# A change to a kernel

A Trainium2 kernel in Tile for eight cores. Each change is traced through the code before it is run; then its result is given, and at the end why.

## The reference

~~~python
import jax, jax.numpy as jnp
from jax import lax
import numpy as np
D_MODEL = 2048
BATCH = 1
SEQ = 256
DEPTH = 1
PLE_DIM = 256
CONV_WIDTH = D_MODEL // 2
CONV_K = 3
HG_DK = 128
HG_DV = 128
HG_HEADS = (D_MODEL // 2) // HG_DV
CHUNK = 32
D_FF = ((8 * D_MODEL // 3 + 127) // 128) * 128
LN_EPS = 1e-5
RMS_EPS = 1e-6
ALPHA = (2.0 * DEPTH) ** 0.25
BETA = (8.0 * DEPTH) ** -0.25
MIX_SIZES = (CONV_WIDTH,) * 3 + (HG_HEADS * HG_DK,) * 2 + (HG_HEADS * HG_DV,) * 2 + (D_MODEL,) * 2
MIX_COLS = sum(MIX_SIZES)
kernel_name = "hybrid_conv_hgrn2_macaron_deepnorm"
def _split_points():
    return [int(s) for s in np.cumsum(MIX_SIZES)[:-1]]
def layer_norm(x, g, b):
    xf = x.astype(jnp.float32)
    mu = xf.mean(-1, keepdims=True)
    var = jnp.square(xf - mu).mean(-1, keepdims=True)
    y = (xf - mu) * lax.rsqrt(var + LN_EPS) * g.astype(jnp.float32) + b.astype(jnp.float32)
    return y.astype(x.dtype)
def swiglu(x, w_in, w_out):
    a, u = jnp.split(x @ w_in, 2, axis=-1)
    return (jax.nn.silu(a) * u) @ w_out
def causal_dwconv(u, w):
    return lax.conv_general_dilated(
        u, w[:, None, :].astype(u.dtype), window_strides=(1,), padding=[(CONV_K - 1, 0)],
        dimension_numbers=("NWC", "WIO", "NWC"), feature_group_count=u.shape[-1])
def short_conv_mixer(b_gate, c_gate, h, w_conv):
    return b_gate * causal_dwconv(c_gate * h, w_conv)
def chunked_gla(q, k, v, logf):
    bsz, s, h, dk = q.shape
    dv = v.shape[-1]
    n = s // CHUNK
    def to_chunks(t):
        return t.reshape(bsz, n, CHUNK, h, t.shape[-1]).transpose(1, 0, 3, 2, 4)
    qc, kc, vc, gc = to_chunks(q), to_chunks(k), to_chunks(v), to_chunks(logf)
    causal = jnp.tril(jnp.ones((CHUNK, CHUNK), dtype=bool))[:, :, None]
    def step(state, inp):
        qb, kb, vb, gb = inp
        cum = jnp.cumsum(gb, axis=2)
        o_inter = jnp.einsum('bhck,bhkv->bhcv', qb * jnp.exp(cum), state)
        diff = cum[:, :, :, None, :] - cum[:, :, None, :, :]
        decay = jnp.exp(jnp.where(causal, diff, -jnp.inf))
        scores = jnp.einsum('bhtk,bhsk,bhtsk->bhts', qb, kb, decay)
        o_intra = jnp.einsum('bhts,bhsv->bhtv', scores, vb)
        last = cum[:, :, -1:, :]
        new_state = (jnp.exp(last[:, :, 0, :])[..., None] * state
                     + jnp.einsum('bhsk,bhsv->bhkv', kb * jnp.exp(last - cum), vb))
        return new_state, o_inter + o_intra
    s0 = jnp.zeros((bsz, h, dk, dv), jnp.float32)
    _, o = lax.scan(step, s0, (qc, kc, vc, gc))
    return o.transpose(1, 0, 3, 2, 4).reshape(bsz, s, h, dv)
def hgrn2_mixer(q_raw, f_raw, i_in, g_raw, lower_bound, norm_w):
    bsz, s, _ = q_raw.shape
    f32 = jnp.float32
    q = jax.nn.silu(q_raw.astype(f32)).reshape(bsz, s, HG_HEADS, HG_DK)
    lb = lower_bound.reshape(HG_HEADS, HG_DK)
    f = lb + (1.0 - lb) * jax.nn.sigmoid(f_raw.astype(f32)).reshape(bsz, s, HG_HEADS, HG_DK)
    k = 1.0 - f
    v = i_in.astype(f32).reshape(bsz, s, HG_HEADS, HG_DV)
    o = chunked_gla(q, k, v, jnp.log(f))
    o = o * lax.rsqrt(jnp.mean(jnp.square(o), -1, keepdims=True) + RMS_EPS) * norm_w.astype(f32)
    o = o * jax.nn.silu(g_raw.astype(f32).reshape(bsz, s, HG_HEADS, HG_DV))
    return o.reshape(bsz, s, HG_HEADS * HG_DV).astype(q_raw.dtype)
def setup_float32(seed: int = 0) -> dict:
    key = jax.random.key(0)
    ks = jax.random.split(key, 18)
    nrm = lambda k, shape, scale: jax.random.normal(k, shape, jnp.float32) * scale
    L = DEPTH
    return {
        "x": nrm(ks[0], (BATCH, SEQ, D_MODEL), 1.0),
        "p": nrm(ks[1], (L, BATCH, SEQ, PLE_DIM), 1.0),
        "ln_g": 1.0 + nrm(ks[2], (L, 4, D_MODEL), 0.02),
        "ln_b": nrm(ks[3], (L, 4, D_MODEL), 0.02),
        "ffn1_w_in": nrm(ks[4], (L, D_MODEL, 2 * D_FF), D_MODEL ** -0.5),
        "ffn1_w_out": nrm(ks[5], (L, D_FF, D_MODEL), BETA * D_FF ** -0.5),
        "mix_w_in": nrm(ks[6], (L, D_MODEL, MIX_COLS), D_MODEL ** -0.5),
        "conv_w": nrm(ks[7], (L, CONV_K, CONV_WIDTH), CONV_K ** -0.5),
        "hg_lower_bound": nrm(ks[8], (L + 1, HG_HEADS * HG_DK), 0.1),
        "hg_norm_w": 1.0 + nrm(ks[9], (L, HG_DV), 0.02),
        "branch_w_conv": nrm(ks[10], (L, CONV_WIDTH, D_MODEL), BETA * CONV_WIDTH ** -0.5),
        "branch_w_hgrn": nrm(ks[11], (L, HG_HEADS * HG_DV, D_MODEL), BETA * (HG_HEADS * HG_DV) ** -0.5),
        "mix_w_out": nrm(ks[12], (L, D_MODEL, D_MODEL), BETA * D_MODEL ** -0.5),
        "ffn2_w_in": nrm(ks[13], (L, D_MODEL, 2 * D_FF), D_MODEL ** -0.5),
        "ffn2_w_out": nrm(ks[14], (L, D_FF, D_MODEL), BETA * D_FF ** -0.5),
        "ple_w_gate": nrm(ks[15], (L, D_MODEL, D_MODEL), D_MODEL ** -0.5),
        "ple_w_proj": nrm(ks[16], (L, PLE_DIM, D_MODEL), BETA * PLE_DIM ** -0.5),
    }
def reference_float32(x, p, ln_g, ln_b, ffn1_w_in, ffn1_w_out, mix_w_in, conv_w, hg_lower_bound,
              hg_norm_w, branch_w_conv, branch_w_hgrn, mix_w_out, ffn2_w_in, ffn2_w_out,
              ple_w_gate, ple_w_proj):
    lower_bounds = jnp.cumsum(jax.nn.softmax(hg_lower_bound.astype(jnp.float32), axis=0), axis=0)
    splits = _split_points()
    for i in range(DEPTH):
        x = layer_norm(ALPHA * x + 0.5 * swiglu(x, ffn1_w_in[i], ffn1_w_out[i]), ln_g[i, 0], ln_b[i, 0])
        z = x @ mix_w_in[i]
        b_gate, c_gate, h_conv, q_raw, f_raw, i_in, g_raw, gate_conv, gate_hgrn = jnp.split(z, splits, axis=-1)
        y_conv = short_conv_mixer(b_gate, c_gate, h_conv, conv_w[i])
        y_hgrn = hgrn2_mixer(q_raw, f_raw, i_in, g_raw, lower_bounds[i], hg_norm_w[i])
        merged = (jax.nn.sigmoid(gate_conv) * (y_conv @ branch_w_conv[i])
                  + jax.nn.sigmoid(gate_hgrn) * (y_hgrn @ branch_w_hgrn[i]))
        x = layer_norm(ALPHA * x + merged @ mix_w_out[i], ln_g[i, 1], ln_b[i, 1])
        x = layer_norm(ALPHA * x + 0.5 * swiglu(x, ffn2_w_in[i], ffn2_w_out[i]), ln_g[i, 2], ln_b[i, 2])
        ple = jax.nn.sigmoid(x @ ple_w_gate[i]) * (p[i] @ ple_w_proj[i])
        x = layer_norm(ALPHA * x + ple, ln_g[i, 3], ln_b[i, 3])
    return x
_drawn_inputs = setup_float32
def setup_float32(seed=0):
    import zlib
    import numpy as np
    out = dict(_drawn_inputs(seed))
    spreads = {}
    factors = {'hg_lower_bound': 8.0, 'hg_norm_w': 8.0}
    for name, (base, spread) in spreads.items():
        noise = np.random.default_rng([zlib.crc32(name.encode()), seed]).standard_normal(out[name].shape)
        drawn = base * np.exp(spread * noise) if base else spread * noise
        out[name] = __import__('jax').numpy.asarray(drawn.astype(out[name].dtype))
    for name, factor in factors.items():
        out[name] = (out[name] * factor).astype(out[name].dtype)
    return out
def setup_inputs():
    return {k: jnp.asarray(v).astype(jnp.bfloat16) for k, v in setup_float32(0).items()}
def reference(**inputs):
    out = reference_float32(**{k: v.astype(jnp.float32) for k, v in inputs.items()})
    return jax.tree.map(lambda v: v.astype(jnp.bfloat16), out)
~~~

## The kernel

This version passes the check below. Parts that the changes do not touch are left out, as marked.

~~~python
import numpy as np
import ml_dtypes
from concourse import mybir
import concourse.bass as bass
from concourse.kernels.custom_comms import mesh
S8 = ("core_a", "core_b", "hbm")
RG = [list(range(8))]
BF = mybir.dt.bfloat16
I32 = mybir.dt.int32
F32 = mybir.dt.float32
ACT = mybir.ActivationFunctionType
ALU = mybir.AluOpType
AX = mybir.AxisListType.X
ET = mybir.EngineType
ALPHA = 2.0 ** 0.25
LN_EPS = 1e-5
RMS_EPS = 1e-6
FF = 688
KT = [128, 128, 128, 128, 128, 48]
def input_shard_spec():
    return {
        "ffn1_w_out": (None, S8, None),
        "ffn2_w_out": (None, S8, None),
        "conv_w": (None, None, S8),
        "hg_lower_bound": (None, S8),
        "branch_w_conv": (None, None, S8),
        "branch_w_hgrn": (None, None, S8),
        "mix_w_out": (None, S8, None),
        "ple_w_gate": (None, None, S8),
        "ple_w_proj": (None, None, S8),
    }
def _levels():
    s = np.arange(128)[:, None]
    t = np.arange(128)[None, :]
    out = np.full((128, 128), -1.0, np.float32)
    for l in range(7):
        m = 64 >> l
        out[(s // (2 * m) == t // (2 * m)) & ((s // m) % 2 == 0) & ((t // m) % 2 == 1)] = l
    out[s == t] = 7
    return out
def kernel(tc, ins, outs):
    nc = tc.nc
    PE, V, A, G, SP = nc.tensor, nc.vector, nc.scalar, nc.gpsimd, nc.sync
# ... lines 44 to 50 left out
    with tc.sbuf_pool(name="wts", bufs=1) as wp, tc.sbuf_pool(name="acts", bufs=1) as ap, \
# ... lines 52 to 54 left out
        def bank(n, dt=F32):
            return pp.tile([128, 512 if dt == F32 else 1024], dt, name=f"bank{n}", tag=f"bank{n}")
        issued = []
        window = [1600000]
        def wload(out, in_, nbytes):
            i = SP.dma_start(out=out, in_=in_)
            acc = 0
            for prev, n in reversed(issued):
                acc += n
                if acc + nbytes > window[0]:
                    tc.add_manual_dep(i.ins, prev.ins.name, sync_dep, reason="load window")
                    break
            issued.append((i, nbytes))
        x_d = ins["x"][0]
        xraw = [ap.tile([128, 2048], BF, name=f"xraw{h}", tag=f"xraw{h}") for h in range(2)]
        for c in range(2):
            wload(xraw[0][:, c * 1024:(c + 1) * 1024], x_d[0:128, c * 1024:(c + 1) * 1024], 128 * 2048)
        ident = ap.tile([128, 128], BF, name="ident")
        A.dma_start(out=ident[:], in_=ident_d[:, :])
        onesr = ap.tile([128, 128], BF, name="onesr")
        V.memset(onesr[:], 1.0 / 128.0)
        wins = [wp.tile([128, 1408], BF, name=f"win{k}") for k in range(16)]
        for t in wins:
            V.memset(t[:, 1392:1408], 0.0)
        wtail = wp.tile([128, 2048], BF, name="wtail")
        V.memset(wtail[:], 0.0)
        hTs = [ap.tile([128, 6, 128], BF, name=f"hT{h}") for h in range(2)]
        for t in hTs:
            V.memset(t[64:128, 5, :], 0.0)
        masks = ap.tile([128, 8, 128], BF, name="masks")
        lev = wk.tile([128, 128], BF, name="lev", tag="SX")
        A.dma_start(out=lev[:], in_=levels_d[:, :])
        for l in range(8):
            G.tensor_scalar(masks[:, l, :], lev[:], float(l), None, op0=ALU.is_equal)
        raws = [ap.tile([64, 128], BF, name=f"raw_{key}") for key in ("ln_g", "ln_b")]
        craw = ap.tile([6, 128], BF, name="craw")
        praw = ap.tile([128, 2, 256], BF, name="praw")
        def load_small():
            for key, raw in zip(("ln_g", "ln_b"), raws):
                wload(raw[:], ins[key][0].rearrange("l (j p) -> (l j) p", p=128), 20000)
            wload(craw[0:3, :], ins["conv_w"][0], 10000)
            wload(craw[3:5, :], ins["hg_lower_bound"][:, :], 10000)
            wload(craw[5:6, :], ins["hg_norm_w"][:, :], 10000)
        def load_small2():
            wload(praw[:], ins["p"][0, 0].rearrange("(h t) c -> t h c", h=2), 128 * 1024)
        def load_ffn(n, otags, mid=None):
# ... lines 101 to 115 left out
            for k in range(6):
                t = wtail if k == 5 else wp.tile([128, 2048], BF, name=f"wout{n}_{k}", tag=otags[k])
# ... lines 118 to 124 left out
        def load_mix():
# ... lines 126 to 128 left out
            for nm, lo, hi in (("hg", 3, 7), ("cv", 0, 3), ("gt", 0, 2)):
                ts = []
                for k in range(16):
                    if k % 4 == 0:
                        c = 128 * (hi - lo) if nm != "gt" else 512
                        t = wp.tile([128, 4, c], BF, name=f"mix_{nm}{k // 4}", tag=f"mix_{nm}{k // 4}")
# ... lines 135 to 145 left out
        def load_rows(key, nk, cols, tag):
            per = 2048 // cols
            ts = []
            for i in range((nk + per - 1) // per):
                n = min(per, nk)
                t = wp.tile([128, n, cols], BF, name=f"w_{key}{i}", tag=tag[i])
                if n > 1:
                    for c in range(0, n, n // 2):
                        r0 = (i * per + c) * 128
                        wload(t[:, c:c + n // 2], ins[key][0, r0:r0 + n * 64, :].rearrange("(k p) n -> p k n", p=128), n * 64 * cols * 2)
                else:
                    for c in range(0, cols, cols // 2):
                        wload(t[:, 0, c:c + cols // 2], ins[key][0, i * 128:(i + 1) * 128, c:c + cols // 2], 64 * cols * 2)
                ts += [t[:, k, :] for k in range(n)]
            return ts
        def mm(dst, lhsT, rhs, start, stop):
            PE.matmul(dst, lhsT, rhs, start=start, stop=stop)
        def a2a(h, send, recv):
            mesh.tile_mesh_alltoall_device(tc, recv, send, replica_groups=RG, stream=f"s{h}")
        def allgather(h, dst, mine, pat="R p f -> S p R f"):
            mesh.tile_mesh_allgather_device(tc, dst, mine, pat, replica_groups=RG, stream=f"s{h}")
        def gather_many(stream, pairs, order=None):
            with tc.collective(replica_groups=RG, shared_outs=[d for d, _ in pairs], sems=len(pairs), stream=stream) as cc:
                incs = [cc.remote_dma_broadcast_einops(d, m, remote_sem=sem, repeat="R p f -> S p R f")
                        for (d, m), sem in zip(pairs, cc.sems)]
                for n in order or range(len(pairs)):
                    cc.wait_inc(cc.sems[n], incs[n], acquire=[pairs[n][0]])
        def ffn_k(h, banks, k, x, ms=range(11)):
            for m in ms:
                bk = banks[m // 4]
                mm(bk[:, (m % 4) * 128:(m % 4 + 1) * 128], wins[k][:, m * 128:(m + 1) * 128], x(k),
                   k == 0 and m % 4 == 0, k == 15 and m in (3, 7, 10))
        def ffn_end(h, banks, k0, x, hook=None):
            for ms in (range(0, 4), range(4, 8), range(8, 11)):
                for k in range(k0, 16):
                    ffn_k(h, banks, k, x, ms)
                if ms[0] == 0 and hook is not None:
                    hook()
        def ffn_act(h, banks, hook=None, early=False):
            hT = hTs[h]
            sa = w1.tile([128, 6, 128], F32, name="sa", tag="D")
            v3 = lambda t: t.rearrange("p (a b) -> p a b", b=128)
            A.activation(sa[:, 0:4, :].rearrange("p a b -> p (a b)"), banks[0][:], ACT.Silu)
            def first():
                V.tensor_mul(hT[0:64, 0:3, :], sa[0:64, 0:3, :], v3(banks[1][64:128, 128:512]))
                V.tensor_mul(hT[64:128, 0:2, :], sa[64:128, 0:2, :], v3(banks[1][0:64, 256:512]))
            if early:
                first()
            A.activation(sa[:, 4, :], banks[1][:, 0:128], ACT.Silu)
            A.activation(sa[0:64, 5, :], banks[1][0:64, 128:256], ACT.Silu)
            if not early:
                first()
            if hook is not None:
                hook()
            V.tensor_mul(hT[0:64, 3:6, :], sa[0:64, 3:6, :], v3(banks[2][64:128, 0:384]))
            V.tensor_mul(hT[64:128, 2:5, :], sa[64:128, 2:5, :], v3(banks[2][0:64, 0:384]))
        def down_q(h, q, send, lhs, rhs, nk, engs, bn, scale=None):
            b = bank(bn)
            for k in range(nk):
                for j in range(4):
                    mm(b[:, j * 128:(j + 1) * 128], lhs(k, q * 4 + j), rhs(k), k == 0 and j == 0, k == nk - 1 and j == 3)
            dst = send[:, :, q * 4:(q + 1) * 4, :].rearrange("p s j t -> p j s t")
            src = b[:].rearrange("p (j s t) -> p j s t", j=4, s=8)
            if engs[q] == "v":
                if scale is None:
                    V.tensor_copy(dst, src)
                else:
                    V.tensor_scalar(dst, src, scale, None, op0=ALU.mult)
            else:
                A.activation(dst, src, ACT.Copy, scale=1.0 if scale is None else scale)
        def ffn_down_q(h, q, send, w, engs, bn):
            down_q(h, q, send, lambda k, j: w[1][k][:, j * 128:(j + 1) * 128], lambda k: hTs[h][:, k, :], 6, engs, bn)
        def down_pairs(send, w, bns, hook=None):
            db = [bank(n) for n in bns]
            k01, k25 = (0, 1), (2, 3, 4, 5)
            for n, (q, ks) in enumerate(((0, k01), (1, k01), (2, k01), (3, k01), (0, k25), (1, k25), (2, k25), (3, k25))):
                for k in ks:
                    for j in range(4):
                        mm(db[q][:, j * 128:(j + 1) * 128], w[1][k][:, (q * 4 + j) * 128:(q * 4 + j + 1) * 128], hTs[1][:, k, :],
                           k == 0 and j == 0, k == 5 and j == 3)
                if n == 2 and hook is not None:
                    hook()
                if 5 in ks:
                    dst = send[:, :, q * 4:(q + 1) * 4, :].rearrange("p s j t -> p j s t")
                    src = db[q][:].rearrange("p (j s t) -> p j s t", j=4, s=8)
                    if q < 3:
                        A.copy(dst, src)
                    else:
                        V.tensor_copy(dst[:, 0:2], src[:, 0:2])
                        A.copy(dst[:, 2:4], src[:, 2:4])
        recvs = [ap.tile([128, 8, 256], BF, name=f"recv{h}") for h in range(2)]
        xalls = [ap.tile([128, 8, 256], BF, name=f"xall{h}") for h in range(2)]
        yalls = [ap.tile([128, 8, 256], BF, name=f"yall{h}", tag=f"yall{h}") for h in range(0)]
        def new_send():
            return wk.tile([128, 8, 16, 16], BF, name="send", tag="send")
        def rs(h, send):
            a2a(h, send[:].rearrange("p s j t -> p s (j t)"), recvs[h][:])
        def ln_sum(h, pe=None):
            if pe is not None:
                r0 = bank(pe)[:, 0:256]
                for r in range(8):
                    mm(r0, ident[:], recvs[h][:, r, :], r == 0, r == 7)
                return r0
            rv = recvs[h][:].rearrange("p r f -> p (r f)")
            r2 = w1.tile([128, 1024], BF, name="r2", tag="r2")
            V.tensor_add(r2[:], rv[:, 0:1024], rv[:, 1024:2048])
            r1 = w1.tile([128, 512], BF, name="r1", tag="SM")
            V.tensor_add(r1[:], r2[:, 0:512], r2[:, 512:1024])
            r0 = w1.tile([128, 256], F32, name="r0")
            V.tensor_add(r0[:], r1[:, 0:256], r1[:, 256:512])
            return r0[:]
        def ln_y(r0, scale, axh):
            y = wk.tile([128, 2, 256], F32, name="y")
            V.scalar_tensor_tensor(y[:, 0, :], r0, scale, axh[:].rearrange("p j t -> p (j t)"), op0=ALU.mult, op1=ALU.add)
            return y
        def ln_stats(h, y, act=False):
            st = wk.tile([128, 2, 16], F32, name="st")
            yr = y[:].rearrange("p a (j t) -> p a t j", j=16)
            if act:
                A.activation(y[:, 1, :], y[:, 0, :], ACT.Square)
                V.tensor_reduce(st[:, 0, :], yr[:, 0], op=ALU.add, axis=AX)
                V.tensor_reduce(st[:, 1, :], yr[:, 1], op=ALU.add, axis=AX)
            else:
                V.tensor_mul(y[:, 1, :], y[:, 0, :], y[:, 0, :])
                V.tensor_reduce(st[:], yr, op=ALU.add, axis=AX)
            return st
        def ln_mm(st, bn):
            b = bank(bn)
            PE.matmul(b[:, 0:32], onesd[:], st[:].rearrange("p a t -> p (a t)"), start=True, stop=True)
            return b
        bc = lambda v: v.unsqueeze(1).to_broadcast([128, 16, 16])
        bj = lambda v: v.unsqueeze(2).to_broadcast([128, 16, 16])
        def ln_head(y, b):
            s2 = wk.tile([128, 4, 16], F32, name="s2")
            mean, v_, r_, t_ = (s2[:, i, :] for i in range(4))
            V.tensor_copy(mean, b[:, 0:16])
            V.scalar_tensor_tensor(t_, b[:, 0:16], -1.0, mean, op0=ALU.mult, op1=ALU.mult)
            V.tensor_add(v_, b[:, 16:32], t_)
            A.activation(r_, v_, ACT.Abs_reciprocal_sqrt, bias=epsl[:])
            return mean, r_
        def ln_mid(y, mr, li):
            yn = wk.tile([128, 16, 16], F32, name="yn")
            V.tensor_sub(yn[:], y[:, 0, :].rearrange("p (j t) -> p j t", j=16), bc(mr[0]))
            V.tensor_mul(yn[:], yn[:], bj(lng[:, li, :]))
            return yn
        def ln_tail(yn, mr, li):
            V.tensor_mul(yn[:], yn[:], bc(mr[1]))
            yb = wk.tile([128, 16, 16], BF, name="yb")
            dst = yb[:].rearrange("p t j -> p j t") if li == 2 else yb[:]
            V.tensor_tensor(dst, yn[:], bj(lnb[:, li, :]), op=ALU.add)
            return yb
        def ln_apply(h, y, b, li):
            mr = ln_head(y, b)
            yn = ln_mid(y, mr, li)
            return ln_tail(yn, mr, li), yn
        def ln_resid(h, yn, li):
            a = ap.tile([128, 16, 16], F32, name=f"ax{li}_{h}", tag=f"axn{h}{li % 2}")
            V.scalar_tensor_tensor(a[:], yn[:], ALPHA, bj(lnba[:, li, :]), op0=ALU.mult, op1=ALU.add)
            return a
        def ln_finish(h, y, b, li):
            yb, yn = ln_apply(h, y, b, li)
            allgather(h, xalls[h][:], yb[:].rearrange("p j t -> p (j t)"))
            return ln_resid(h, yn, li) if li < 2 else None
        xf = [lambda j, h=h: xalls[h][:, :, j * 16:(j + 1) * 16] for h in range(2)]
        ffn1 = load_ffn(1, [f"wout{k}" for k in range(5)])
        def warm(n, bn):
            b = bank(bn)
            for _ in range(n):
                PE.matmul(b[:, 0:128], onesr[:], onesr[:], start=True, stop=True)
        warm(28, 5)
        xT = [ap.tile([128, 16, 128], BF, name=f"xT{h}", tag=f"yall{h}") for h in range(2)]
        def x_transpose(h):
            for q in range(2):
                b = bank(6 + q, BF)
                for j in range(8):
                    PE.transpose(b[:, j * 128:(j + 1) * 128], xraw[h][:, (q * 8 + j) * 128:(q * 8 + j + 1) * 128], ident[:])
                dst = xT[h][:, q * 8:(q + 1) * 8, :].rearrange("p a b -> p (a b)")
                (V.tensor_copy if q == 0 else A.copy)(dst, b[:])
# ... lines 324 to 326 left out
        sends = [new_send(), None]
        def down_ko(send, w, k, dbk):
            for j in range(16):
                mm(dbk[j // 4][:, (j % 4) * 128:(j % 4 + 1) * 128], w[1][k][:, j * 128:(j + 1) * 128], hTs[0][:, k, :],
                   k == 0 and j % 4 == 0, k == 5 and j % 4 == 3)
        BK = (2, 3, 5, 7, 9, 12, 14)
# ... lines 333 to 353 left out
        cst = ap.tile([128, 8], F32, name="cst")
        lng = ap.tile([128, 4, 16], F32, name="lng")
        lnb = ap.tile([128, 4, 16], F32, name="lnb")
        lnba = ap.tile([128, 4, 16], F32, name="lnba")
        lbt = ap.tile([128, 6], F32, name="lbt")
        normw = cst[:, 5:6]
        fA, fB, lbn = lbt[:, 2:3], lbt[:, 3:4], lbt[:, 4:5]
        epsr = ap.tile([128, 1], F32, name="epsr")
        V.memset(epsr[:], RMS_EPS)
        epsl = ap.tile([128, 1], F32, name="epsl")
        V.memset(epsl[:], LN_EPS)
        scr = ap.tile([128, 1], F32, name="scr")
        def act_set(fn):
            A.activation(scr[:], epsr[:], fn)
        SILU, RSQ = ACT.Silu, ACT.Abs_reciprocal_sqrt
        onesd = ap.tile([128, 128], F32, name="onesd")
        V.memset(onesd[:], 1.0 / 2048.0)
        axs = [ap.tile([128, 16, 16], F32, name=f"ax0_{h}", tag=f"axn{h}1") for h in range(2)]
# ... lines 372 to 393 left out
        def stats0():
            yy.append(ln_y(r0, 0.5, axs[0]))
            act_set(RSQ)
            yy.append(ln_stats(0, yy[0], act=True))
        ffn_act(1, bks[1], stats0)
        y0, st0 = yy
        sends[1] = new_send()
        ax1 = [None, None]
        def ln1():
            ax1[0] = ln_finish(0, y0, ln_mm(st0, 3), 0)
            act_set(SILU)
# ... lines 405 to 413 left out
        def load_emb(k):
            if k == 2:
                load_small2()
            else:
                wpj.extend(load_rows("ple_w_proj", 2, 256, ["mix_cv0"]))
        ffn2 = load_ffn(2, ["mix_hg0", "mix_hg1", "mix_hg2", "mix_hg3", "mix_gt0"], load_emb)
        wg = load_rows("ple_w_gate", 16, 256, ["mix_gt2", "mix_gt3"])
        class Half:
            pass
        HS = [Half(), Half()]
        def group(nm, h, k0, k1):
            n = 3 if nm == "cv" else 4
            o = HS[h]
            if k0 == 0:
                setattr(o, nm, bank({"hg": (0, 0), "cv": (1, 7), "gt": (6, 6)}[nm][h]))
            bk = getattr(o, nm)
            for k in range(k0, k1):
                for m in range(n):
                    mm(bk[:, m * 128:(m + 1) * 128], mixw[nm][k][:, m * 128:(m + 1) * 128], xf[h](k),
                       k == 0 and m == 0, k == 15 and m == n - 1)
        def gla_act(h):
            o, b0 = HS[h], HS[h].hg
            o.suf = w1.tile([128, 128], F32, name="suf")
            o.pre = w1.tile([128, 128], F32, name="pre")
            V.memset(o.suf[:], 1.0)
            th = w1.tile([128, 128], F32, name="th")
            o.kq = wk.tile([128, 2, 128], BF, name="kq")
# ... lines 441 to 444 left out
            o.vT = w1.tile([128, 128], BF, name="vT")
            A.copy(o.vT[:], b0[:, 256:384])
            o.sg = wk.tile([128, 128], F32, name="sg")
            A.activation(o.sg[:], b0[:, 384:512], ACT.Silu)
        def gla_levels(h, lo, hi):
            o = HS[h]
            if lo == 0:
                o.KD = wk.tile([128, 6, 128], BF, name="KD")
                o.QD = wk.tile([128, 7, 128], BF, name="QD")
                V.tensor_mul(o.QD[:, 0, :], o.pre[:], o.kq[:, 1, :])
            for l in range(lo, hi):
                m = 1 << l
                sv = o.suf[:].rearrange("p (n w) -> p n w", w=2 * m)
                pv = o.pre[:].rearrange("p (n w) -> p n w", w=2 * m)
                bcd = [128, 64 // m, m]
                if l < 6 or h == 0:
                    V.tensor_mul(sv[:, :, 0:m], sv[:, :, 0:m], pv[:, :, 2 * m - 1:2 * m].to_broadcast(bcd))
                if l < 6 or h == 1:
                    V.tensor_mul(pv[:, :, m:2 * m], pv[:, :, m:2 * m], pv[:, :, m - 1:m].to_broadcast(bcd))
                if l < 6:
                    V.tensor_mul(o.KD[:, l, :], o.suf[:], o.kq[:, 0, :])
                    V.tensor_mul(o.QD[:, l + 1, :], o.pre[:], o.kq[:, 1, :])
                else:
                    o.x = ap.tile([128, 128], BF, name=f"kx{h}")
                    V.tensor_mul(o.x[:], (o.suf, o.pre)[h][:], o.kq[:, h, :])
        def gla_v(h):
            o = HS[h]
            tb = bank((7, 0)[h], BF)
            PE.transpose(tb[:, 0:128], o.vT[:], ident[:])
            o.v = ap.tile([128, 128], BF, name=f"v{h}")
            A.copy(o.v[:], tb[:, 0:128])
        def gla_scores(h):
            o = HS[h]
            s0, s1 = bank((3, 5)[h]), bank((4, 0)[h])
            o.SM = w1.tile([128, 8, 128], BF, name="SM", tag="D")
            for l in range(8):
                sb = s0 if l < 4 else s1
                kk = o.kq[:, 0, :] if l in (6, 7) else o.KD[:, 5 - l, :]
                qq = o.kq[:, 1, :] if l == 7 else o.QD[:, 6 - l, :]
                mm(sb[:, (l % 4) * 128:(l % 4 + 1) * 128], kk, qq, True, True)
            if h == 1:
                o.ob = bank(1)
                mm(o.ob[:, 128:256], HS[0].x[:], o.x[:], True, True)
            for c, sb in ((0, s0), (1, s1)):
                sl = slice(c * 4, c * 4 + 4)
                V.tensor_mul(o.SM[:, sl, :].rearrange("p a b -> p (a b)"), sb[:], masks[:, sl, :].rearrange("p a b -> p (a b)"))
            if h == 1:
                o.SX = wk.tile([128, 128], BF, name="SX")
                A.copy(o.SX[:], o.ob[:, 128:256])
        def gla_out(h):
            o = HS[h]
            if h == 0:
                o.ob = bank(5)
            for l in range(8):
                mm(o.ob[:, 0:128], o.v[:], o.SM[:, l, :], l == 0, l == 7 and h == 0)
            if h == 1:
                mm(o.ob[:, 0:128], HS[0].v[:], o.SX[:], False, True)
            o.o2 = wk.tile([128, 128], BF, name="o2")
            A.activation(o.o2[:], o.ob[:, 0:128], ACT.Square)
            o.on = w1.tile([128, 128], F32, name="on")
            V.scalar_tensor_tensor(o.on[:], o.ob[:, 0:128], normw, o.sg[:], op0=ALU.mult, op1=ALU.mult)
        def gla_norm(h):
            o = HS[h]
            mm(o.ob[:, 256:384], onesr[:], o.o2[:], True, True)
            rs_ = w1.tile([128, 128], F32, name="rs")
            A.activation(rs_[:], o.ob[:, 256:384], ACT.Abs_reciprocal_sqrt, bias=epsr[:])
            V.tensor_mul(o.ysend[:, 1, :], o.on[:], rs_[:])
            o.yall = ap.tile([128, 8, 256], BF, name="yall", tag=f"yall{h}")
            allgather(h, o.yall[:], o.ysend[:].rearrange("p a b -> p (a b)"))
        def conv(h):
            o, b1 = HS[h], HS[h].cv
            o.ysend = wk.tile([128, 2, 128], BF, name="ysend")
            cc = w1.tile([128, 384], F32, name="cc", tag="r2")
            A.copy(cc[:], b1[:, 0:384])
            o.u = ap.tile([128, 130], F32, name=f"u{h}")
            if h == 0:
                G.memset(o.u[:, 0:2], 0.0)
            else:
                G.tensor_copy(o.u[:, 0:2], HS[0].u[:, 128:130])
            G.tensor_mul(o.u[:, 2:130], cc[:, 128:256], cc[:, 256:384])
            o.cc = cc
        def conv_taps(h):
            o, cc = HS[h], HS[h].cc
            cvt = w1.tile([128, 3, 128], F32, name="cvt", tag="SM")
            for i in range(3):
                A.activation(cvt[:, i, :], o.u[:, i:i + 128], ACT.Copy, scale=cst[:, i:i + 1])
            G.tensor_add(cvt[:, 0, :], cvt[:, 0, :], cvt[:, 1, :])
            G.tensor_add(cvt[:, 0, :], cvt[:, 0, :], cvt[:, 2, :])
            G.tensor_mul(o.ysend[:, 0, :], cvt[:, 0, :], cc[:, 0:128])
        def gates(h):
            o = HS[h]
            o.tg = wk.tile([128, 4, 128], F32, name="tg")
            A.activation(o.tg[:].rearrange("p a b -> p (a b)"), o.gt[:], ACT.Tanh, scale=0.5)
        def branch_mm(h, g):
            o = HS[h]
            bb = bank((2, (5, 0)[h])[g])
            wt = (bwc, bwh)[g]
            for jj in range(2):
                for r in range(8):
                    mm(bb[:, jj * 128:(jj + 1) * 128], wt[r][:, jj * 128:(jj + 1) * 128],
                       o.yall[:, r, g * 128:(g + 1) * 128], r == 0, r == 7)
            if g == 0:
                o.mg2 = w1.tile([128, 512], F32, name="mg2", tag="SM")
            sl = slice(g * 256, g * 256 + 256)
            V.scalar_tensor_tensor(o.mg2[:, sl], o.tg[:].rearrange("p a b -> p (a b)")[:, sl], 1.0, bb[:, 0:256], op0=ALU.add, op1=ALU.mult)
        def branch_end(h):
            o = HS[h]
            o.mg = wk.tile([128, 2, 128], BF, name="mg")
            V.tensor_add(o.mg[:].rearrange("p a b -> p (a b)"), o.mg2[:, 0:256], o.mg2[:, 256:512])
        def mixout(h, engs):
            o = HS[h]
            send = new_send()
            for q in range(4):
                down_q(h, q, send, lambda k, j: wmo[k][:, j * 128:(j + 1) * 128], lambda k: o.mg[:, k, :], 2, engs,
                       ((1, 3, 4, 2), (0, 5, 4, 1))[h][q], 0.5)
            rs(h, send)
        group("hg", 0, 0, 16)
        r1 = ln_sum(1, pe=2)
        gla_act(0)
        act_set(RSQ)
        y1 = ln_y(r1, 0.5, axs[1])
        st1 = ln_stats(1, y1)
        group("cv", 0, 0, 8)
        b1 = ln_mm(st1, 7)
        mr1 = ln_head(y1, b1)
        yn1 = ln_mid(y1, mr1, 0)
        yb1 = ln_tail(yn1, mr1, 0)
        allgather(1, xalls[1][:], yb1[:].rearrange("p j t -> p (j t)"))
        gla_levels(0, 0, 7)
        group("cv", 0, 8, 16)
        gla_v(0)
        conv(0)
        conv_taps(0)
        warm(16, 3)
        group("hg", 1, 0, 10)
        gla_scores(0)
        group("hg", 1, 10, 16)
        gla_out(0)
        group("gt", 0, 0, 3)
        gla_norm(0)
        act_set(SILU)
        gla_act(1)
        ax1[1] = ln_resid(1, yn1, 0)
        group("gt", 0, 3, 16)
        gla_v(1)
        gates(0)
        act_set(RSQ)
        gla_levels(1, 0, 3)
        branch_mm(0, 0)
        branch_mm(0, 1)
        branch_end(0)
        gla_levels(1, 3, 6)
        group("cv", 1, 0, 5)
        mixout(0, "aaaa")
        gla_levels(1, 6, 7)
        group("cv", 1, 5, 12)
        gla_scores(1)
        group("cv", 1, 12, 16)
        conv(1)
        group("gt", 1, 0, 1)
        gla_out(1)
        conv_taps(1)
        y0 = ln_y(ln_sum(0, pe=3), 1.0, ax1[0])
        st0 = ln_stats(0, y0, act=True)
        gla_norm(1)
        group("gt", 1, 1, 4)
        pT = ap.tile([128, 2, 2, 128], BF, name="pT")
        bp = bank(1, BF)
        for hh in range(2):
            for c in range(2):
                PE.transpose(bp[:, (hh * 2 + c) * 128:(hh * 2 + c + 1) * 128], praw[:, hh, c * 128:(c + 1) * 128], ident[:])
        A.copy(pT[:].rearrange("p a b c -> p (a b c)"), bp[:, 0:512])
        group("gt", 1, 4, 6)
        ax2 = [None, None]
        ax2[0] = ln_finish(0, y0, ln_mm(st0, 4), 1)
        group("gt", 1, 6, 16)
        act_set(SILU)
        gates(1)
        act_set(RSQ)
        branch_mm(1, 0)
        branch_mm(1, 1)
        branch_end(1)
        pjs = []
        for h in range(2):
            b = bank((7, 3)[h])
            for c in range(2):
                mm(b[:, 0:256], pT[:, h, c, :], wpj[c], c == 0, c == 1)
            pj = wk.tile([128, 256], F32, name="pj")
            V.tensor_scalar(pj[:], b[:, 0:256], 0.5, None, op0=ALU.mult)
            pjs.append(pj)
        fb = ((7, 6, 3), (0, 4, 5))
        bks = [[bank(n) for n in fb[0]], None]
        mixout(1, "aaaa")
        for k in range(5):
            ffn_k(0, bks[0], k, xf[0])
        y1 = ln_y(ln_sum(1), 1.0, ax1[1])
        st1 = ln_stats(1, y1)
        for k in range(5, 9):
            ffn_k(0, bks[0], k, xf[0])
        ax2[1] = ln_finish(1, y1, ln_mm(st1, 2), 1)
        act_set(SILU)
        for k in range(9, 12):
            ffn_k(0, bks[0], k, xf[0])
        ffn_end(0, bks[0], 12, xf[0])
        ffn_act(0, bks[0])
        bks[1] = [bank(n) for n in fb[1]]
        wgs = []
        for i in range(2):
            t = wp.tile([128, 8, 256], BF, name=f"wgs{i}", tag=f"wout{i}")
            for k in range(8):
                wgs.append(t[:, k, :])
        sends = [new_send(), None]
        for k in range(5):
            ffn_k(1, bks[1], k, xf[1])
        dbk = [bank(n) for n in (1, 2, 7, 6)]
        kb = 5
        for k, n in enumerate((0, 0, 0, 0, 0, 0)):
            down_ko(sends[0], ffn2, k, dbk)
            for _ in range(n):
                ffn_k(1, bks[1], kb, xf[1])
                kb += 1
        for q in range(4):
            dst = sends[0][:, :, q * 4:(q + 1) * 4, :].rearrange("p s j t -> p j s t")
            (V.tensor_copy if q % 2 == 0 else A.copy)(dst, dbk[q][:].rearrange("p (j s t) -> p j s t", j=4, s=8))
        rs(0, sends[0])
        ax3 = [None, None]
        for j in range(16):
            A.activation(wgs[j], wg[j], ACT.Copy, scale=lng[:, 2, j:j + 1])
        lgb = wk.tile([128, 16, 33], BF, name="lgb", tag="QD")
        G.memset(lgb[:], 0.0)
        G.tensor_copy(lgb[:, :, 0], lng[:, 2, :])
        G.tensor_copy(lgb[:, :, 32], lnb[:, 2, :])
        y0 = ln_y(ln_sum(0), 0.5, ax2[0])
        st0 = ln_stats(0, y0, act=True)
        while kb < 9:
            ffn_k(1, bks[1], kb, xf[1])
            kb += 1
        ffn_end(1, bks[1], 9, xf[1])
        ffn_act(1, bks[1], early=True)
        act_set(RSQ)
        ax3[0] = ln_finish(0, y0, ln_mm(st0, 3), 2)
        act_set(SILU)
        out = outs[0][0]
        x3 = [xalls[h][:].rearrange("p r f -> p (r f)").rearrange("p (n j) -> p n j", j=16) for h in range(2)]
        fgb = ap.tile([128, 2, 256], BF, name="fgb")
        crow2 = wk.tile([33, 256], BF, name="crow2", tag="tg")
        G.memset(crow2[:], 0.0)
        for i, key in enumerate(("ln_g", "ln_b")):
            wload(fgb[:, i, :], ins[key][0, 3:4, bass.ds(pid * 256, 256)].to_broadcast([128, 256]), 128 * 512)
            wload(crow2[i * 32:i * 32 + 1, :], ins[key][0, 2:3, bass.ds(pid * 256, 256)], 512)
        gown = wk.tile([128, 2], F32, name="gown")
        V.tensor_copy(gown[:], lng[:, 2, bass.ds(pidv * 2, 2)])
        gd = wk.tile([128, 2, 128], BF, name="gd", tag="QD")
        for c in range(2):
            V.tensor_scalar(gd[:, c, :], ident[:], gown[:, c:c + 1], None, op0=ALU.mult)
        def own_cols(h):
            xr = wk.tile([128, 2, 128], BF, name="xr")
            V.tensor_copy(xr[:], x3[h][:, :, bass.ds(pidv * 2, 2)].rearrange("p n j -> p j n"))
            return xr
        def ple(h, xr):
            bs = (bank(3), bank(4))
            b2 = bank(5, BF)
            tp = w1.tile([128, 256], F32, name="tp", tag="SM")
            y = wk.tile([128, 2, 256], F32, name="y")
            fs = wk.tile([128, 2, 2], F32, name="fs")
            for c in range(2):
                PE.transpose(b2[:, c * 128:(c + 1) * 128], xr[:, c, :], ident[:])
            for c in range(2):
                sl = slice(c * 128, (c + 1) * 128)
                for j in range(16):
                    mm(bs[c][:, 0:128], x3[h][:, :, j], wg[j][:, sl], j == 0, j == 15)
                A.activation(tp[:, sl], bs[c][:, 0:128], ACT.Tanh, scale=0.5)
                if c == 1:
                    act_set(RSQ)
                V.scalar_tensor_tensor(tp[:, sl], tp[:, sl], 1.0, pjs[h][:, sl], op0=ALU.add, op1=ALU.mult)
                V.scalar_tensor_tensor(y[:, 0, sl], b2[:, sl], ALPHA, tp[:, sl], op0=ALU.mult, op1=ALU.add, accum_out=fs[:, c, 0:1])
                A.activation(y[:, 1, sl], y[:, 0, sl], ACT.Square, accum_out=fs[:, c, 1:2])
            return y, fs
        def ple_folded(h, rw, xr, out0):
            bs = (bank(7), bank(1))
            b2 = bank(2)
            tp = w1.tile([128, 256], F32, name="tp", tag="SM")
            y = wk.tile([128, 2, 256], F32, name="y")
            fs = wk.tile([128, 2, 2], F32, name="fs")
            col = wk.tile([128, 2], F32, name="col")
            dg = w1.tile([128, 8, 16], F32, name="dg", tag="D")
            srv = sr[:].rearrange("p r (a t) -> p a r t", a=3)
            V.tensor_copy(rw[:], srv[0:33, 2])
            V.scalar_tensor_tensor(dg[:], srv[:, 1], 0.5, ident[:].rearrange("p (r t) -> p r t", r=8),
                                   op0=ALU.mult, op1=ALU.mult, accum_out=col[:, 0:1])
            V.tensor_scalar(col[:, 1:2], col[:, 0:1], 2.0 * ALPHA, None, op0=ALU.mult)
            rwv = rw[:].rearrange("p r t -> p (r t)")
            for c in range(2):
                sl = slice(c * 128, (c + 1) * 128)
                for j in range(16):
                    mm(bs[c][:, 0:128], x3[h][:, :, j], wgs[j][:, sl], j == 0, False)
                if c == 0:
                    for d in range(2):
                        mm(b2[:, d * 128:(d + 1) * 128], xr[:, d, :], gd[:, d, :], d == 0, False)
            for c in range(2):
                sl = slice(c * 128, (c + 1) * 128)
                mm(bs[c][:, 0:128], rwv, crow[:, sl], False, True)
                A.activation(tp[:, sl], bs[c][:, 0:128], ACT.Tanh, scale=col[:, 0:1])
            mm(b2[:, 0:256], rwv, crow2[:], False, True)
            for c in range(2):
                sl = slice(c * 128, (c + 1) * 128)
                V.scalar_tensor_tensor(tp[:, sl], tp[:, sl], 1.0, pjs[h][:, sl], op0=ALU.add, op1=ALU.mult)
                V.scalar_tensor_tensor(y[:, 0, sl], b2[:, sl], col[:, 1:2], tp[:, sl], op0=ALU.mult, op1=ALU.add, accum_out=fs[:, c, 0:1])
                if c == 0:
                    A.activation(y[:, 1, sl], y[:, 0, sl], ACT.Square, accum_out=fs[:, c, 1:2])
                else:
                    last = V.scalar_tensor_tensor(y[:, 1, sl], y[:, 0, sl], 1.0, y[:, 0, sl], op0=ALU.mult, op1=ALU.mult, accum_out=fs[:, c, 1:2])
            gather_many("s1", [out0, (frv[h], fs[:].rearrange("p c a -> p (c a)"))], (1, 0))
            return y, last
        def final_stats(fr):
            s8 = wk.tile([128, 8], F32, name="s8")
            sm, m, q, v, r = s8[:, 0:2], s8[:, 2:3], s8[:, 3:4], s8[:, 4:5], s8[:, 5:6]
            V.tensor_reduce(sm, fr[:].rearrange("p n a -> p a n"), op=ALU.add, axis=AX)
            V.scalar_tensor_tensor(q, s8[:, 0:1], -1.0, s8[:, 0:1], op0=ALU.mult, op1=ALU.mult)
            V.tensor_scalar(m, s8[:, 0:1], 1.0 / 2048.0, None, op0=ALU.mult)
            V.scalar_tensor_tensor(v, s8[:, 1:2], 2048.0, q, op0=ALU.mult, op1=ALU.add)
            A.activation(r, v, ACT.Abs_reciprocal_sqrt, scale=1.0 / 2048.0 ** 2, bias=epsl[:])
            return m, r
        falls = [None, None]
        def final(h, y, mr, pool=False):
            m, r = mr
            fo = wk.tile([128, 256], BF, name="fo")
            if pool:
                G.tensor_scalar(y[:, 1, :], y[:, 0, :], m, r, op0=ALU.subtract, op1=ALU.mult)
                G.tensor_mul(y[:, 1, :], y[:, 1, :], fgb[:, 0, :])
                G.tensor_add(fo[:], y[:, 1, :], fgb[:, 1, :])
            else:
                V.scalar_tensor_tensor(y[:, 1, :], y[:, 0, :], m, fgb[:, 0, :], op0=ALU.subtract, op1=ALU.mult)
                V.scalar_tensor_tensor(fo[:], y[:, 1, :], r, fgb[:, 1, :], op0=ALU.mult, op1=ALU.add)
            fall = ap.tile([128, 2048], BF, name=f"fall{h}", tag=f"xraw{h}")
            falls[h] = fall
            fv = fall[:].rearrange("p (r f) -> p r f", r=8)
            if h == 0:
                return fv, fo[:]
            gather_many("s1", [(fv[g * 32:(g + 1) * 32], fo[g * 32:(g + 1) * 32, :]) for g in range(4)])
        def store(h, after=None):
            i = SP.dma_start(out=out[h * 128:(h + 1) * 128, :], in_=falls[h][:])
            if after is not None:
                tc.add_manual_dep(i.ins, after.ins.name, sync_dep, reason="small gather first")
        sends[1] = new_send()
        xr0 = own_cols(0)
        down_pairs(sends[1], ffn2, (7, 6, 1, 2))
        rs(1, sends[1])
        fr = [ap.tile([128, 16, 2], F32, name=f"fr{h}") for h in range(2)]
        frv = [f[:].rearrange("p (r c) a -> p r (c a)", r=8) for f in fr]
        sr = wk.tile([128, 8, 48], F32, name="sr", tag="KD")
        tail = [xalls[1][:], frv[0], sr[:]]
        incs = [0] * len(tail)
        cc = None
        def send_one(n, mine):
            incs[n] = cc.remote_dma_broadcast_einops(tail[n], mine, remote_sem=cc.sems[n], repeat="R p f -> S p R f")
        def recv_one(n):
            cc.wait_inc(cc.sems[n], incs[n], acquire=[tail[n]])
        def last_sum():
            r0 = bank(0)[:, 0:256]
            for r in range(6):
                mm(r0, ident[:], recvs[1][:, r, :], r == 0, r == 5)
            axr = wk.tile([128, 256], F32, name="axr", tag="yn")
            V.tensor_add(axr[:], recvs[1][:, 6, :], recvs[1][:, 7, :])
            V.scalar_tensor_tensor(axr[:], axr[:], 0.5, ax2[1][:].rearrange("p j t -> p (j t)"), op0=ALU.mult, op1=ALU.add)
            y16 = wk.tile([128, 16, 16], BF, name="yb")
            V.scalar_tensor_tensor(y16[:].rearrange("p t j -> p j t"), r0.rearrange("p (j t) -> p j t", j=16), 0.5, axr[:].rearrange("p (j t) -> p j t", j=16),
                                   op0=ALU.mult, op1=ALU.add)
            send_one(0, y16[:].rearrange("p t j -> p (t j)"))
            recv_one(0)
            sq = wk.tile([128, 16, 16], F32, name="sq", tag="yn")
            A.activation(sq[:], y16[:], ACT.Square)
            st = wk.tile([128, 2, 16], F32, name="st")
            V.tensor_reduce(st[:, 0, :], y16[:], op=ALU.add, axis=AX)
            V.tensor_reduce(st[:, 1, :], sq[:], op=ALU.add, axis=AX)
            return st
        f0 = ple(0, xr0)
        block = tc.collective(replica_groups=RG, shared_outs=tail, sems=3, stream="s1")
# ... lines 823 to 826 left out
        for j in range(12):
            mm(cb[0:33, 0:256], lgb[:, j, :], wg[j], j == 0, False)
        b1 = ln_mm(st1, 3)
        for j in range(12, 16):
            mm(cb[0:33, 0:256], lgb[:, j, :], wg[j], False, j == 15)
        crow = wk.tile([33, 256], BF, name="crow", tag="kq")
        rw = wk.tile([33, 8, 16], BF, name="rw", tag="kq")
        ns = wk.tile([128, 3, 16], F32, name="ns")
        nt = wk.tile([128, 2, 16], F32, name="nt")
        A.activation(nt[:, 0, :], b1[:, 0:16], ACT.Square)
        V.tensor_scalar(ns[:, 0, :], b1[:, 0:16], -1.0, None, op0=ALU.mult)
        V.tensor_scalar(ns[:, 2, :], b1[:, 0:16], -1.0, None, op0=ALU.mult)
        V.scalar_tensor_tensor(nt[:, 1, :], b1[:, 16:32], LN_EPS, nt[:, 0, :], op0=ALU.add, op1=ALU.subtract)
        A.activation(ns[:, 1, :], nt[:, 1, :], ACT.Abs_reciprocal_sqrt)
        V.scalar_tensor_tensor(ns[32:33, 2, :], nt[32:33, 1, :], 0.0, ns[32:33, 1, :], op0=ALU.max, op1=ALU.mult)
# ... lines 842 to 847 left out
        m0 = final_stats(fr[0])
        act_set(SILU)
        out0 = final(0, f0[0], m0)
        f1 = ple_folded(1, rw, xr1, out0)
        act_set(RSQ)
        store(0, f1[1])
        final(1, f1[0], final_stats(fr[1]))
# ... lines 855 to 857 left out
~~~

## The check

Each version is built for the chip and then run in the instruction-level simulator with its race detector on. The run must end, and the outputs must be finite and agree with the reference within bounds. A version can fail by a data race, a semaphore race, a deadlock, NaN or inf, wrong values, a read of memory that it has not written, or a refusal by the build. The simulator fills memory that was never written with NaN and refuses most reads of bytes that still belong to an earlier tile. Tile gives a tile its slot at its first write; tiles of one tag take their slots in the order in which the code first writes them, while other ready work may be reordered; a deadlock over slots is found when the kernel is built. The race detector takes semaphore waits and drains, with what follows from them, as order. Queue order serves between TensorE's matmuls and transposes, except in the row-tile case below; on another engine it does not order a compute instruction's write after an earlier compute instruction's read, whatever the distance. It also counts as data races, when nothing orders them, two engines on one PSUM bank and 32-partition quadrant, reads included; two matmuls from different row tiles of one tiling mode into one bank and quadrant; and two Pool instructions in which different Q7 cores both read or both write the same 16 partitions, the cores being counted from each operand's start partition. A wait on an engine's compute instruction covers its earlier compute instructions. Most reads of SBUF or PSUM bytes last written under another tensor's name are refused, padding included.

## Change 1, to the kernel above

~~~diff
--- before.py
+++ after.py
@@ -215,7 +215,7 @@
                 A.activation(dst, src, ACT.Copy, scale=1.0 if scale is None else scale)
         def ffn_down_q(h, q, send, w, engs, bn):
             down_q(h, q, send, lambda k, j: w[1][k][:, j * 128:(j + 1) * 128], lambda k: hTs[h][:, k, :], 6, engs, bn)
-        def down_pairs(send, w, bns, hook=None):
+        def down_pairs(send, w, bns, hook=None, hk=2):
             db = [bank(n) for n in bns]
             k01, k25 = (0, 1), (2, 3, 4, 5)
             for n, (q, ks) in enumerate(((0, k01), (1, k01), (2, k01), (3, k01), (0, k25), (1, k25), (2, k25), (3, k25))):
@@ -223,7 +223,7 @@
                     for j in range(4):
                         mm(db[q][:, j * 128:(j + 1) * 128], w[1][k][:, (q * 4 + j) * 128:(q * 4 + j + 1) * 128], hTs[1][:, k, :],
                            k == 0 and j == 0, k == 5 and j == 3)
-                if n == 2 and hook is not None:
+                if n == hk and hook is not None:
                     hook()
                 if 5 in ks:
                     dst = send[:, :, q * 4:(q + 1) * 4, :].rearrange("p s j t -> p j s t")
@@ -545,12 +545,17 @@
                        o.yall[:, r, g * 128:(g + 1) * 128], r == 0, r == 7)
             if g == 0:
                 o.mg2 = w1.tile([128, 512], F32, name="mg2", tag="SM")
-            sl = slice(g * 256, g * 256 + 256)
-            V.scalar_tensor_tensor(o.mg2[:, sl], o.tg[:].rearrange("p a b -> p (a b)")[:, sl], 1.0, bb[:, 0:256], op0=ALU.add, op1=ALU.mult)
-        def branch_end(h):
-            o = HS[h]
-            o.mg = wk.tile([128, 2, 128], BF, name="mg")
-            V.tensor_add(o.mg[:].rearrange("p a b -> p (a b)"), o.mg2[:, 0:256], o.mg2[:, 256:512])
+                o.mg = wk.tile([128, 2, 128], BF, name="mg")
+            tv = o.tg[:].rearrange("p a b -> p (a b)")
+            if g == 0:
+                V.scalar_tensor_tensor(o.mg2[:, 0:256], tv[:, 0:256], 1.0, bb[:, 0:256], op0=ALU.add, op1=ALU.mult)
+                return
+            for jj in range(2):
+                lo = slice(jj * 128, jj * 128 + 128)
+                sl = slice(256 + jj * 128, 384 + jj * 128)
+                V.scalar_tensor_tensor(o.mg2[:, sl], tv[:, sl], 1.0, bb[:, lo], op0=ALU.add, op1=ALU.mult)
+            for jj in range(2):
+                V.tensor_add(o.mg[:, jj, :], o.mg2[:, jj * 128:jj * 128 + 128], o.mg2[:, 256 + jj * 128:384 + jj * 128])
         def mixout(h, engs):
             o = HS[h]
             send = new_send()
@@ -592,7 +597,6 @@
         gla_levels(1, 0, 3)
         branch_mm(0, 0)
         branch_mm(0, 1)
-        branch_end(0)
         gla_levels(1, 3, 6)
         group("cv", 1, 0, 5)
         mixout(0, "aaaa")
@@ -608,22 +612,22 @@
         st0 = ln_stats(0, y0, act=True)
         gla_norm(1)
         group("gt", 1, 1, 4)
+        group("gt", 1, 4, 7)
+        ax2 = [None, None]
+        ax2[0] = ln_finish(0, y0, ln_mm(st0, 4), 1)
+        group("gt", 1, 7, 10)
         pT = ap.tile([128, 2, 2, 128], BF, name="pT")
         bp = bank(1, BF)
         for hh in range(2):
             for c in range(2):
                 PE.transpose(bp[:, (hh * 2 + c) * 128:(hh * 2 + c + 1) * 128], praw[:, hh, c * 128:(c + 1) * 128], ident[:])
         A.copy(pT[:].rearrange("p a b c -> p (a b c)"), bp[:, 0:512])
-        group("gt", 1, 4, 6)
-        ax2 = [None, None]
-        ax2[0] = ln_finish(0, y0, ln_mm(st0, 4), 1)
-        group("gt", 1, 6, 16)
+        group("gt", 1, 10, 16)
         act_set(SILU)
         gates(1)
         act_set(RSQ)
         branch_mm(1, 0)
         branch_mm(1, 1)
-        branch_end(1)
         pjs = []
         for h in range(2):
             b = bank((7, 3)[h])
@@ -639,11 +643,11 @@
             ffn_k(0, bks[0], k, xf[0])
         y1 = ln_y(ln_sum(1), 1.0, ax1[1])
         st1 = ln_stats(1, y1)
-        for k in range(5, 9):
+        for k in range(5, 10):
             ffn_k(0, bks[0], k, xf[0])
         ax2[1] = ln_finish(1, y1, ln_mm(st1, 2), 1)
         act_set(SILU)
-        for k in range(9, 12):
+        for k in range(10, 12):
             ffn_k(0, bks[0], k, xf[0])
         ffn_end(0, bks[0], 12, xf[0])
         ffn_act(0, bks[0])
@@ -668,7 +672,7 @@
             (V.tensor_copy if q % 2 == 0 else A.copy)(dst, dbk[q][:].rearrange("p (j s t) -> p j s t", j=4, s=8))
         rs(0, sends[0])
         ax3 = [None, None]
-        for j in range(16):
+        for j in range(10):
             A.activation(wgs[j], wg[j], ACT.Copy, scale=lng[:, 2, j:j + 1])
         lgb = wk.tile([128, 16, 33], BF, name="lgb", tag="QD")
         G.memset(lgb[:], 0.0)
@@ -682,8 +686,11 @@
         ffn_end(1, bks[1], 9, xf[1])
         ffn_act(1, bks[1], early=True)
         act_set(RSQ)
-        ax3[0] = ln_finish(0, y0, ln_mm(st0, 3), 2)
-        act_set(SILU)
+        def ln3():
+            ax3[0] = ln_finish(0, y0, ln_mm(st0, 3), 2)
+            act_set(SILU)
+            for j in range(10, 16):
+                V.tensor_scalar(wgs[j], wg[j], lng[:, 2, j:j + 1], None, op0=ALU.mult)
         out = outs[0][0]
         x3 = [xalls[h][:].rearrange("p r f -> p (r f)").rearrange("p (n j) -> p n j", j=16) for h in range(2)]
         fgb = ap.tile([128, 2, 256], BF, name="fgb")
@@ -708,11 +715,12 @@
             y = wk.tile([128, 2, 256], F32, name="y")
             fs = wk.tile([128, 2, 2], F32, name="fs")
             for c in range(2):
-                PE.transpose(b2[:, c * 128:(c + 1) * 128], xr[:, c, :], ident[:])
-            for c in range(2):
                 sl = slice(c * 128, (c + 1) * 128)
                 for j in range(16):
                     mm(bs[c][:, 0:128], x3[h][:, :, j], wg[j][:, sl], j == 0, j == 15)
+                if c == 0:
+                    for d in range(2):
+                        PE.transpose(b2[:, d * 128:(d + 1) * 128], xr[:, d, :], ident[:])
                 A.activation(tp[:, sl], bs[c][:, 0:128], ACT.Tanh, scale=0.5)
                 if c == 1:
                     act_set(RSQ)
@@ -787,8 +795,8 @@
             if after is not None:
                 tc.add_manual_dep(i.ins, after.ins.name, sync_dep, reason="small gather first")
         sends[1] = new_send()
+        down_pairs(sends[1], ffn2, (7, 6, 1, 2), ln3, 0)
         xr0 = own_cols(0)
-        down_pairs(sends[1], ffn2, (7, 6, 1, 2))
         rs(1, sends[1])
         fr = [ap.tile([128, 16, 2], F32, name=f"fr{h}") for h in range(2)]
         frv = [f[:].rearrange("p (r c) a -> p r (c a)", r=8) for f in fr]
~~~

### Trace

1. The hunks in order.
   - `down_pairs` gains `hk=2`; the hook fires at `n == hk`.
   - `branch_mm` absorbs `branch_end`: `mg` is created at g=0, and the g=1 product and the sum are cut into two 128-column halves. It touches `mg2` (tag SM), `mg`, `tg`, and banks 2 and 5 or 0. Both `branch_end` calls go.
   - The `gt` group of half 1 is re-cut; `ln_finish(0, ..., 1)` (bank 4) now precedes the `praw` transposes (bank 1).
   - Half-0 FFN2 steps are cut 5-9 and 10-11 around `ln_finish(1, ..., 1)`.
   - The ScalarE loop over `wgs` covers j=0..9; j=10..15 moves to VectorE inside the new `ln3`.
   - `ln3` wraps `ln_finish(0, ..., 2)` with bank 3 and `act_set(SILU)`.
   - In `ple`, the transposes into bank 5 follow the c=0 matmuls.
   - `down_pairs(..., ln3, 0)` now precedes `own_cols(0)`.

2. `branch_mm` arithmetic, first half: jj=0 has `lo`=0:128, `sl`=256:384. It computes (tg[256:384]+1)*bb[0:128] into mg2[256:384]. For jj=1, `lo`=128:256 and `sl`=384:512. The removed form used sl=256:512 against bb[0:256], which is the same set of pairs. The sums: jj=0 adds mg2[0:128] and mg2[256:384] into mg[:,0,:]; jj=1 adds mg2[128:256] and mg2[384:512] into mg[:,1,:]. All 256 columns of `mg` are written, and `mixout` reads `o.mg[:, k, :]` for k=0,1. The values agree.

3. Is the PSUM read in halves a bank conflict? In `branch_mm` both jj matmul chains are emitted before any V instruction. The jj=1 chain starts with `r == 0`, which clears written-bits over the bank, but the jj=0 chain had already ended at r=7; the Trainium skill's PSUM page says bits are cleared and not data. So bb[0:128] keeps its sum. VectorE reads after TensorE writes of one bank, an ordinary tracked dependency. Each `scalar_tensor_tensor` has one PSUM input (`bb`) and one SBUF input (`tg`). Closed.

4. Do slots of SM or `mg` change order? `mg2` is first written at g=0 as before. Its last readers are the two `tensor_add`s at the end of the g=1 call, before any later tile of tag SM (`cvt` in conv_taps(1), `r1` in ln_sum, `tp`). The tile() call for `mg` moves to g=0, but the slot is given at first write, which is still in the g=1 call. For h=1 the same order holds, before `mixout(1)`. HS[h].mg exists before `mixout(h)`, since g=0 runs before g=1. No printed line still calls `branch_end`.

5. The `gt` cut: before, group 0-1, 1-4, 4-6, 6-16; now 0-1, 1-4, 4-7, 7-10, 10-16. Each k occurs once; start at k=0, m=0 and stop at k=15, m=3 stay. Bank 6 is created at k0==0 only. Between the pieces, TensorE writes bank 3 (`ln_sum(0, pe=3)`), bank 4 (`ln_mm(st0, 4)`) and bank 1 (`ob` and `bp`), none of them bank 6, so the open accumulation keeps its bits.

6. Banks 1 and 4 around that move. Bank 1: `ob` of half 1 is last used in `gla_norm(1)` (columns 256:384), then `bp`, then q=3 of `mixout(1)`. The move only delays `bp`, so the sequence stands. Bank 4: q=2 of `mixout(0)`, then `ln_mm(st0, 4)`, then q=2 of `mixout(1)`. `pT` is copied before the `pjs` matmuls that read it, since `A.copy(pT...)` still precedes `gates(1)`. `praw` is loaded through `load_emb(2)` via `load_ffn` (left out there), long before in code order; a later read cannot lose it.

7. Does `ln_finish(0, ..., 1)` overwrite `xalls[0]` while it is still read? The readers of the previous contents are `group(..., 0, ...)` calls, all ahead of it in code; half 1's `gt` groups read `xalls[1]`. Its place among collectives is still after `gla_norm(1)` and before `rs(1)` in `mixout(1)`. Closed.

8. FFN2 on half 0: k = 0-4, 5-9, 10-11, then `ffn_end` from 12. All sixteen appear once. `ln_mm(st1, 2)` uses bank 2, apart from banks 7, 6, 3 held by `bks[0]`. Closed.

9. `wgs`: two tiles of eight columns blocks. Tile 0 holds j=0..7, all by ScalarE; tile 1 holds j=8,9 by ScalarE and j=10..15 by VectorE. Is any part unwritten when read? `ple_folded` reads `wgs[j]` for all j after `down_pairs` has called `ln3`, so 10+6 blocks are written. `V.tensor_scalar(wgs[j], wg[j], lng[:, 2, j:j+1], None, op0=ALU.mult)` is bf16 in and out in SBUF with an fp32 [128,1] scalar; the VectorE page allows a scalar operand at its own dtype. All start at partition 0, so no quadrant question arises. The value is wg*lng, as before.

10. Does `ln3` see the right objects? It reads `y0`, `st0`, `ax3` when called. The last assignment is `y0 = ln_y(ln_sum(0), 0.5, ax2[0])` and `st0 = ln_stats(0, y0, act=True)`, before the definition; no printed line between there and the call rebinds them. The call passes hook=`ln3` and hk=0, so it fires once, after q=0 with k=0,1 (eight matmuls).

11. PSUM at the hook: `db` is banks 7, 6, 1, 2. Bank 7 is open with partial sums; `ln_mm` writes bank 3, whose former tile is `bks[0][2]`, read out in `ffn_act(0)`. `bks[1]` holds 0, 4, 5. No bank of `db` is cleared. When q=0 returns at n=4 with k=2..5, start is false since k is not 0, and the sum continues. `ple` takes bank 3 after `ln_head` has read it.

12. Could moving the gather behind the first `down_pairs` matmuls make a cycle? `ln_mm` on TensorE waits on `st0`, from `recvs[0]`, from `rs(0, sends[0])`. That was issued earlier from `dbk` copies and does not wait on `down_pairs`. The first `db` matmuls wait on `hTs[1]` from `ffn_act(1)` and on the `dbk` copies. `sends[1]` is first written at n=4, after `ln3`. Code order of collectives stays gather on s0, then `rs(1)` on s1. No cycle.

13. Tag orders: `yn`, `yb` and `s2` are still written by `ln3` before `last_sum`. `lgb` then `gd` on QD, and `crow2` on `tg`, keep their order within the tag; that `gd` and `crow2` now precede the gather concerns other tags. `crow2`, `fgb` and `gown` read only inputs and `lng`, not the layer-norm result.

14. `own_cols(0)` reads `x3[0]`, a view of `xalls[0]`. Had it stayed ahead of `down_pairs`, it would have read the older layer's values. The diff puts it after, so `ln3`'s gather is traced first. It still precedes `ple(0, xr0)`.

15. `ple`: at c=0, sixteen matmuls fill bank 3, then both transposes fill b2 columns 0:256 in bank 5, then Tanh and the V instruction reading `b2[:, 0:128]`. At c=1 no transpose recurs, and `b2[:, 128:256]` is already written. Both TensorE writes precede every VectorE read of that bank. Bank 5 was `bks[1][2]`, consumed in `ffn_act(1)`. Each transpose is 128 aligned bf16 columns, so pairs fill whole words.

16. ScalarE table state: `act_set(RSQ)` stands before `down_pairs`; `ln3` uses the reciprocal root and then `act_set(SILU)`; later copies and Tanh follow. Reordering here costs a load at most, not values.

17. Weighing: no fault emerged. The riskiest new access is the read of `xalls[0]` in `own_cols(0)` and `ple` after a gather now hidden in a hook; the line `down_pairs(sends[1], ffn2, (7, 6, 1, 2), ln3, 0)` standing before `xr0 = own_cols(0)` closes it. The omitted lines around the last collective remain unseen. The forecast is that the version ends cleanly with the right values.

Verdict before the run: it passes the check (chance of passing: 91 in 100).

### Result

The version passed the check.

## Why change 1 passed

A near version gave wrong values:

~~~text
AssertionError: relative error 9.327465e-01 > 2e-2
assert 0.9327464594732147 < 0.02
~~~

From that version to this one:

~~~diff
--- before.py
+++ after.py
@@ -644,9 +644,9 @@
         y1 = ln_y(ln_sum(1), 1.0, ax1[1])
         st1 = ln_stats(1, y1)
-        for k in range(5, 9):
+        for k in range(5, 10):
             ffn_k(0, bks[0], k, xf[0])
         ax2[1] = ln_finish(1, y1, ln_mm(st1, 2), 1)
         act_set(SILU)
-        for k in range(9, 12):
+        for k in range(10, 12):
             ffn_k(0, bks[0], k, xf[0])
         ffn_end(0, bks[0], 12, xf[0])
@@ -691,8 +691,5 @@
             act_set(SILU)
             for j in range(10, 16):
-                if j < 13:
-                    A.activation(wgs[j], wg[j], ACT.Copy, scale=lng[:, 2, j:j + 1])
-                else:
-                    V.tensor_scalar(wgs[j], wg[j], lng[:, 2, j:j + 1], None, op0=ALU.mult)
+                V.tensor_scalar(wgs[j], wg[j], lng[:, 2, j:j + 1], None, op0=ALU.mult)
         out = outs[0][0]
         x3 = [xalls[h][:].rearrange("p r f -> p (r f)").rearrange("p (n j) -> p n j", j=16) for h in range(2)]
@@ -719,9 +716,10 @@
             fs = wk.tile([128, 2, 2], F32, name="fs")
             for c in range(2):
-                PE.transpose(b2[:, c * 128:(c + 1) * 128], xr[:, c, :], ident[:])
-            for c in range(2):
                 sl = slice(c * 128, (c + 1) * 128)
                 for j in range(16):
                     mm(bs[c][:, 0:128], x3[h][:, :, j], wg[j][:, sl], j == 0, j == 15)
+                if c == 0:
+                    for d in range(2):
+                        PE.transpose(b2[:, d * 128:(d + 1) * 128], xr[:, d, :], ident[:])
                 A.activation(tp[:, sl], bs[c][:, 0:128], ACT.Tanh, scale=0.5)
                 if c == 1:
@@ -798,6 +796,6 @@
                 tc.add_manual_dep(i.ins, after.ins.name, sync_dep, reason="small gather first")
         sends[1] = new_send()
+        down_pairs(sends[1], ffn2, (7, 6, 1, 2), ln3, 0)
         xr0 = own_cols(0)
-        down_pairs(sends[1], ffn2, (7, 6, 1, 2), ln3, 0)
         rs(1, sends[1])
         fr = [ap.tile([128, 16, 2], F32, name=f"fr{h}") for h in range(2)]
~~~

The place most easily broken is the read of `xalls[0]` through `x3[0]` in `own_cols(0)`. The gather that fills it with the third layer norm now runs inside the hook `ln3`, and the hook runs only when `down_pairs` reaches `n == hk`. Tile tracks dependencies in the order the code issues instructions, so a read issued before the gather is a legal read of what `xalls[0]` held before, here the second layer norm's output from `ln_finish(0, ..., 1)`.

The line `down_pairs(sends[1], ffn2, (7, 6, 1, 2), ln3, 0)` standing ahead of `xr0 = own_cols(0)` keeps it right. In the near version these two lines are swapped: `xr0` copies the old values, `ple(0, xr0)` transposes them into bank 5 and adds them, times `ALPHA`, as the residual. Nothing is unordered or unwritten, so the only sign is finite wrong output, matching the relative error 0.93 against the limit 2e-2. The other differing hunks compute the same values either way.

In the kernel before the change, `ln_finish(0, y0, ln_mm(st0, 3), 2)` stood inline ahead of `own_cols(0)`, which protected the read. The rule comes from the code and from Tile's access tracking; the message gives only the size of the error.

On a chip. No chip run of this version is shown, and a pass in the simulator leaves that open.

The trace in hindsight. Step 14 decided it: it names the stale read and the order that avoids it. Step 13's "read only inputs and `lng`" holds: `crow2` and `fgb` are loaded from inputs and `gown` reads `lng`. The step's "`lgb` then `gd` on QD, and `crow2` on `tg`" is also right. Step 7's "Its place among collectives is still after `gla_norm(1)` and before `rs(1)`" agrees with the code, `mixout(1)` calling `rs(h, send)` with h=1. Step 6's count of bank 1 users agrees: q=0 of `mixout(0)` and `cv` come earlier. Step 6 leaned on the left-out `load_ffn` for `praw`; the pass settles that, and the unseen lines near the last collective, for the simulator.

To carry over. When a gather is moved into a hook, find where the hook is called and check that every read that needs the gathered values, through any view of the buffer, is issued after that call; if the buffer was already filled before, as `xalls[0]` was here, an earlier read gets the old values and raises no error.
